# A change to a kernel

A Trainium2 kernel in raw Bass. Each change is traced through the code before it is run; then its result is given, and at the end why.

## The inputs

From the reference program:

~~~python
D_MODEL = 1024
BATCH = 1
SEQ = 1024
DEPTH = 1
N_META = 16
BLOCK = 128
SB_HEADS = 8
SB_HEAD_DIM = 64
SB_WIDTH = SB_HEADS * SB_HEAD_DIM
HG_HEADS = 4
HG_EXPAND = 128
HG_HEAD_DIM = 128
HG_F_WIDTH = HG_HEADS * HG_EXPAND
HG_WIDTH = HG_HEADS * HG_HEAD_DIM
MIX_WIDTH = SB_WIDTH + HG_WIDTH
IN_WIDTH = 3 * SB_WIDTH + 2 * HG_F_WIDTH + 2 * HG_WIDTH
D_FF = -(-8 * D_MODEL // (3 * 256)) * 256
RMS_EPS = 1e-6
kernel_name = "hymba_stickbreak_hgrn2_hybrid"
_drawn_inputs = setup_inputs
def setup_inputs(seed: int = 0) -> dict:
    key = jax.random.key(seed)
    ks = jax.random.split(key, 16)
    f32 = jnp.float32
    nrm = lambda k, shape, s: jax.random.normal(k, shape, f32) * s
    return {
        "x": nrm(ks[0], (BATCH, SEQ, D_MODEL), 1.0),
        "meta_tokens": nrm(ks[1], (N_META, D_MODEL), 1.0),
        "norm1_g": 1.0 + nrm(ks[2], (DEPTH, D_MODEL), 0.02),
        "w_in": nrm(ks[3], (DEPTH, D_MODEL, IN_WIDTH), D_MODEL ** -0.5),
        "sb_norm_g": 1.0 + nrm(ks[4], (DEPTH, SB_WIDTH), 0.02),
        "hg_norm_g": 1.0 + nrm(ks[5], (DEPTH, HG_WIDTH), 0.02),
        "hg_lb_logits": nrm(ks[6], (DEPTH + 1, HG_F_WIDTH), 0.5),
        "w_out": nrm(ks[7], (DEPTH, MIX_WIDTH, D_MODEL), MIX_WIDTH ** -0.5),
        "norm2_g": 1.0 + nrm(ks[8], (DEPTH, D_MODEL), 0.02),
        "w_gate": nrm(ks[9], (DEPTH, D_MODEL, D_FF), D_MODEL ** -0.5),
        "w_up": nrm(ks[10], (DEPTH, D_MODEL, D_FF), D_MODEL ** -0.5),
        "w_down": nrm(ks[11], (DEPTH, D_FF, D_MODEL), D_FF ** -0.5),
        "final_norm_g": 1.0 + nrm(ks[12], (D_MODEL,), 0.02),
    }
def setup_inputs(seed=0):
    import zlib
    import numpy as np
    out = dict(_drawn_inputs(seed))
    spreads = {}
    factors = {'sb_norm_g': 4.888, 'hg_norm_g': 7.726, 'norm2_g': 4.975, 'final_norm_g': 2.889}
    for name, (base, spread) in spreads.items():
        noise = np.random.default_rng([zlib.crc32(name.encode()), seed]).standard_normal(out[name].shape)
        drawn = base * np.exp(spread * noise) if base else spread * noise
        out[name] = __import__('jax').numpy.asarray(drawn.astype(out[name].dtype))
    for name, factor in factors.items():
        out[name] = (out[name] * factor).astype(out[name].dtype)
    return out
~~~

## The kernel

This version passes the check below. Parts that the changes do not touch are left out, as marked.

~~~python
import concourse.bass as bass
from concourse import mybir
from contextlib import ExitStack
F32 = mybir.dt.float32
F32R = mybir.dt.float32r
BF16 = mybir.dt.bfloat16
I32 = mybir.dt.int32
ALU = mybir.AluOpType
ACT = mybir.ActivationFunctionType
P = 128
D = 1024
SEQ = 1024
META = 16
L = SEQ + META
# ... lines 15 to 46 left out
def place_of(n):
    _, b, lo, hi, _, _ = PIECES[n]
    off = OFFSETS.get(b, 0)
    return slice(off + lo, off + hi)
# ... lines 51 to 59 left out
def last_piece(row):
    return max(n for n, pc in enumerate(PIECES) if pc[0] * TT + pc[1] == row)
# ... lines 62 to 66 left out
THIRDS = [slice(0, 352), slice(352, 704), slice(704, L)]
# ... lines 68 to 70 left out
USE = {ju: n for n, ju in enumerate(USES)}
# ... lines 72 to 79 left out
CHUNK_NO = {c[0]: n for n, c in enumerate(CHUNKS)}
# ... lines 81 to 87 left out
for _pair, _fill in enumerate((FIRST_FILL, LATER_FILL, LATER_FILL)):
    for _m, _parts in _fill.items():
        FILL.setdefault(_pair * PER_PAIR + _m, []).extend((5 + _pair, _part) for _part in _parts)
SUMS_AT = {n + 4 - e % 2: e for e, n in enumerate(HALF_ENDS[:7])}
# ... lines 92 to 100 left out
NO = {key: m for m, key in enumerate(PRODUCTS)}
LAST = {n: max(m for m, key in enumerate(PRODUCTS) if key[1] == n) for n in range(CHUNKS_GU)}
# ... lines 103 to 105 left out
OUT_NO = {g: n for n, g in enumerate(OUT_SEQ)}
ADDS = [(t, c // 2) for t, c in OUT_SEQ if c % 2]
ADD_NO = {a: n for n, a in enumerate(ADDS)}
# ... lines 109 to 111 left out
def hybrid_layer(nc, x, meta, norm1_g, w_in, sb_g, hg_g, lb_logits, w_out, norm2_g,
# ... lines 113 to 121 left out
    with ctx:
        def sb(name, shape, dt=F32, stack=ctx):
            return stack.enter_context(nc.sbuf_tensor(name, shape, dt))
# ... lines 125 to 152 left out
        U = UNIT * P
        with ExitStack() as heads:
            mixed = sb("mixed", [P, KT, SEQ], stack=heads)
            bq = sb("bq", [P, 2, SEQ], stack=heads)
# ... lines 157 to 159 left out
            with ExitStack() as hg:
                bk = sb("bk", [P, 2, L], stack=hg)
# ... lines 162 to 168 left out
                qd = {h: sb(f"qd{h}", [P, U], stack=hg) for h in (64, 128)}
                spare = mixed[:, 0:4, :].rearrange("p a b -> p (a b)")
                for n, h in enumerate((2, 4)):
                    kd[h] = spare[:, n * U:(n + 1) * U]
                for n, h in enumerate((1, 2, 4, 8, 16, 32)):
                    qd[h] = spare[:, (2 + n) * U:(3 + n) * U]
# ... lines 175 to 206 left out
        K0, K1 = slice(0, UNIT), slice(UNIT, KT)
        T0, T1 = slice(0, HALF), slice(HALF, SEQ)
# ... lines 209 to 215 left out
        def ring(m):
            k = (m + 8) % RING
            if k < 8:
                c = slice(HALF * (k % 4), HALF * (k % 4) + HALF)
# ... lines 220 to 239 left out
        ps = ctx.enter_context(nc.psum_tensor("ps", [P, 8 * HALF], F32))
        def bank(n, w=HALF, rows=P):
            return ps[0:rows, n * HALF:n * HALF + w]
        X_PARTS = [slice(0, HALF), slice(HALF, SEQ)]
        TOKEN_TILES = [slice(t * P, (t + 1) * P) for t in range(TT)]
        META_COLS = slice(SEQ, L)
        MIX_HG = SB_WIDTH // P
        KEY_HALVES = [slice(0, P // 2), slice(P // 2, P)]
        QUARTERS = [slice(32 * i, 32 * i + 32) for i in range(4)]
# ... lines 249 to 251 left out
        def turned_group(weights, tile, cols, psum, a_hi=act_hi, a_lo=act_lo, steps=range(KT)):
            for k in steps:
                c = slice(k * CW + tile * P, k * CW + tile * P + P)
# ... lines 255 to 259 left out
        def out_part(slot, k0, cols, psum):
            for k in range(UNIT):
                c = slice(k * HALF, (k + 1) * HALF)
# ... lines 263 to 325 left out
        class Norm:
# ... lines 327 to 333 left out
            def cols(self, t, rows):
                return META_COLS if rows == META else bass.ts(t, P)
            def stats(self, act, t, s, rows=P):
                act.wait_ge(self.normed.sem, self.normed.free(t + 1))
                nc.scalar.activation(self.square[0:rows, s], self.src(t, s, rows), ACT.Square,
                                     accum_out=ssq[0:rows, s:s + 1]).then_inc(self.summed.sem, 1)
                act.wait_ge(self.summed.sem, self.summed.done(t + 1))
                nc.scalar.activation(std[0:rows, s:s + 1], ssq[0:rows, s:s + 1], ACT.Sqrt,
                                     scale=1.0 / D, bias=eps[0:rows]).then_inc(self.rooted.sem, 1)
            def high(self, act, t, s, rows=P):
                act.wait_ge(self.turned.sem, self.turned.done(t + 1))
                for b in range(2):
                    src = bank(2 * s + b).rearrange("p (k t) -> p k t", k=4)[:, :, 0:rows]
                    nc.scalar.activation(self.a_hi[:, 4 * b:4 * b + 4, self.cols(t, rows)], src, ACT.Copy)\
                        .then_inc(self.hi.sem, 1)
            def scale(self, dve, t, s, rows=P):
                dve.wait_ge(self.rooted.sem, self.rooted.done(t + 1))
                nc.vector.reciprocal(rstd[0:rows, s:s + 1], std[0:rows, s:s + 1]).then_inc(self.inverted.sem, 1)
                dve.wait_ge(self.inverted.sem, self.inverted.done(t + 1))
                dve.wait_ge(self.turned.sem, self.turned.free(t + 1))
                nc.vector.scalar_tensor_tensor(self.dst[0:rows, s], self.src(t, s, rows), rstd[0:rows, s:s + 1],
                                               gain[0:rows], ALU.mult, ALU.mult).then_inc(self.normed.sem, 1)
            def low(self, dve, t, s, rows=P):
                for b in range(2):
                    dve.wait_ge(self.hi.sem, self.hi.done(2 * t + b + 1))
                    src = bank(2 * s + b).rearrange("p (k t) -> p k t", k=4)[:, :, 0:rows]
                    c = self.cols(t, rows)
# ... lines 361 to 363 left out
            def transposes(self, pe, t, s, rows=P):
                pe.wait_ge(self.normed.sem, self.normed.done(t + 1))
                pe.wait_ge(self.lo.sem, self.lo.free(2 * t + 2))
                for k in range(KT):
                    last = nc.tensor.transpose(bank(2 * s + k // 4)[:, (k % 4) * P:(k % 4) * P + rows],
                                               self.dst[0:rows, s, k * P:(k + 1) * P], ident[0:rows, 0:rows])
# ... lines 370 to 372 left out
        n1 = Norm("n1", lambda t, s, rows: x_in[:, t, :] if t < TT else x_meta[:], x_norm, x_sq, act_hi, act_lo)
        def load_chunk(sp, name):
# ... lines 375 to 384 left out
            else:
                two = {"A": (HGF, HGI), "B": (HGQ, HGG)}[kind] if j < 4 else (SBK, SBV)
                parts = [(dst[:, :, b * P:(b + 1) * P], w_in_v[:, :, c + j % 4 * P:c + (j % 4 + 1) * P])
                         for b, c in enumerate(two)]
            for d, src in parts:
                sp.dma_start(d, src).then_inc(w_came.sem, 16 if len(parts) == 2 else 32)
        CHUNK_HALVES = [slice(0, CHUNK // 2), slice(CHUNK // 2, CHUNK)]
        def copy_part(name, c):
            return nc.scalar.activation(slots[slot_of(name)][0][:, c], w_raw[:, c], ACT.Copy)
        def high_chunk(act, name, free=None, part=None):
# ... lines 395 to 400 left out
            last = copy_part(name, slice(0, CHUNK) if part is None else CHUNK_HALVES[part])
            if part != 0:
                last.then_inc(w_high.sem, 1)
        def low_chunk(dve, name, part=None):
            n, (hi_, lo_) = CHUNK_NO[name], slots[slot_of(name)]
            c = slice(0, CHUNK) if part is None else CHUNK_HALVES[part]
# ... lines 407 to 415 left out
            n = USE[j, u]
            b, par, kind = bank_of(n), j % 2, u.rstrip("012")
            part = 0 if kind == "bm" else int(u[-1])
            cols = THIRDS[part] if kind in "ab" else X_PARTS[part]
            w = cols.stop - cols.start
            steps = range(KT) if piece is None else range(KT // 2 * piece, KT // 2 * (piece + 1))
            if not piece:
                back = 2 if USES[n][0] < 5 else 1
                if n >= back:
                    pe.wait_ge(p_evac.sem, p_evac.done(n - back + 1))
                    if j == 5 and u == "a0":
                        pe.wait_ge(p_evac.sem, p_evac.done(n))
                if u in ("a0", "a1") and 0 < j < 5:
                    pe.wait_ge(g_silu.sem, g_silu.done(2 * j - 1 + part))
                if kind in "ab":
                    pe.wait_ge(w_low.sem, w_low.done(CHUNK_NO["A", j] + 1))
                if kind in "qg":
                    pe.wait_ge(w_low.sem, w_low.done(CHUNK_NO["B", j if j < 4 else j - j % 2] + 1))
            if kind == "a":
                last = turned_group(slots[0], 0, cols, bank(b, w), steps=steps)
            elif kind == "b":
                last = turned_group(slots[0], 1, cols, bank(b, w), steps=steps)
            elif kind == "q":
                last = turned_group(slots[1], 0 if j < 4 else j % 2, cols, bank(b), steps=steps)
            elif kind == "g":
                last = turned_group(slots[1], 1, cols, bank(b), steps=steps)
            elif kind == "bt":
                pe.wait_ge(p_evac.sem, p_evac.done(USE[j, "b2"] + 1))
                for c in range(UNIT):
                    a = part * HALF + c * P
                    last = nc.tensor.transpose(bank(b)[:, c * P:(c + 1) * P], bv[:, par, a:a + P], ident[:])
            else:
                last = nc.tensor.transpose(bank(b, P, META), bv[:, par, META_COLS], ident[:])
            if piece != 0:
                last.then_inc(p_done.sem, 1)
        def evacuate(act, j, u):
            n = USE[j, u]
            b, par, kind = bank_of(n), j % 2, u.rstrip("012")
            part = 0 if kind == "bm" else int(u[-1])
            cols = THIRDS[part] if kind in "ab" else X_PARTS[part]
            w = cols.stop - cols.start
            act.wait_ge(p_done.sem, p_done.done(n + 1))
            if kind == "a" and j < 4:
                nc.scalar.activation(bf[:, par, cols], bank(b, w), ACT.Sigmoid)
                last = nc.scalar.activation(bk[:, par, cols], bank(b, w), ACT.Sigmoid, scale=-1.0)
            elif kind == "a":
                own = min(cols.stop, SEQ) - cols.start
                last = nc.scalar.activation(bf[:, par, META + cols.start:META + cols.start + own],
                                            bank(b, own), ACT.Copy)
                if own < w:
                    last = nc.scalar.activation(bf[:, par, 0:META], bank(b, w)[:, own:], ACT.Copy)
            elif kind in ("b", "bt"):
                last = nc.scalar.activation(bv[:, par, cols], bank(b, w), ACT.Copy)
            elif kind == "bm":
                last = nc.scalar.activation(bv_meta[0:META, par], bank(b, P, META), ACT.Copy)
            elif kind == "q":
                last = nc.scalar.activation(bq[:, par, cols], bank(b), ACT.Copy)
            else:
                if j >= 2 and not part:
                    act.wait_ge(h_mixed.sem, h_mixed.done(2 * (j - 1)))
                if j == 1 and not part:
                    act.wait_ge(n1.normed.sem, n1.normed.done(TT + 1))
                last = nc.scalar.activation(gate_buf[par][:, cols], bank(b), ACT.Sigmoid)
            last.then_inc(p_evac.sem, 1)
        def right(ap, h):
            return ap.rearrange("p (b two j) -> p b two j", two=2, j=h)[:, :, 1, :]
        def unit_scores(pe, n):
            head, half = UNITS[n]
            par = head % 2
            pe.wait_ge(tree.sem, tree.done(8 * n + 8))
            pe.wait_ge(started.sem, started.done(n + 1 if half == 0 else n))
            if n:
                pe.wait_ge(advanced.sem, advanced.done(4 * n))
                pe.wait_ge(o_evac.sem, o_evac.done(n))
                pe.wait_ge(h_root.sem, h_root.done(n))
            if half == 0 and head:
                pe.wait_ge(h_scaled.sem, h_scaled.done(2 * head))
            for c in range(UNIT):
                last = nc.tensor.transpose(bank(6)[:, c * P:(c + 1) * P], kd[128][:, c * P:(c + 1) * P], ident[:])
            last.then_inc(k_turned.sem, 1)
# ... lines 496 to 512 stand in the diff
            pe.wait_ge(k_nat.sem, k_nat.done(n + 1))
            for c in range(UNIT):
                a = (UNIT * half + c) * P
                last = nc.tensor.matmul(bank(6)[:, c * P:(c + 1) * P], kd_nat[:, c * P:(c + 1) * P],
                                        bv[:, head % 2, a:a + P], start=True, stop=True)
            last.then_inc(grown.sem, 1)
        def unit_outputs(pe, n):
            head, half = UNITS[n]
            pe.wait_ge(placed.sem, placed.done(12 * n + 12))
            pe.wait_ge(advanced.sem, advanced.done(4 * n + 3))
            for c in range(UNIT):
                cc, a = slice(c * P, (c + 1) * P), (UNIT * half + c) * P
                nc.tensor.matmul(bank(0)[:, cc], bv[:, head % 2, a:a + P], scores[:, cc], start=True, stop=False)
                last = nc.tensor.matmul(bank(0)[:, cc], state[:, c], qd[128][:, cc], start=False, stop=True)
            last.then_inc(o_done.sem, 1)
        def unit_sums(pe, n):
            pe.wait_ge(h_square.sem, h_square.done(n + 1))
            for c in range(UNIT):
                for rows in QUARTERS:
                    last = nc.tensor.matmul(bank(4)[rows, 2 * P + c:2 * P + c + 1],
                                            (kd_nat, scores)[n % 2][:, c * P + rows.start:c * P + rows.stop],
                                            ones[:, 0:1], start=True, stop=True)
            last.then_inc(h_sum.sem, 1)
        def unit_spread(pe, n):
            pe.wait_ge(h_wide.sem, h_wide.done(n + 1))
            for c in range(UNIT):
                last = nc.tensor.transpose(bank(1 + n % 2)[:, c * P:(c + 1) * P],
                                           (kd_nat, scores)[n % 2][:, c * P:(c + 1) * P], ident[:])
            last.then_inc(h_spread.sem, 1)
        def meta_transpose(pe, head):
            pe.wait_ge(meta_k.sem, meta_k.done(2 * head + 2))
            if head:
                pe.wait_ge(advanced.sem, advanced.done(8 * head))
            nc.tensor.transpose(bank(6, P, META), meta_decay[:, META:], ident[:]).then_inc(meta_turned.sem, 1)
        def meta_growth(pe, head):
            pe.wait_ge(meta_nat.sem, meta_nat.done(head + 1))
            nc.tensor.matmul(bank(6, P), meta_rows[:], bv_meta[0:META, head % 2],
                             start=True, stop=True).then_inc(meta_grown.sem, 1)
        def recurrence_tensor(pe):
            for h in range(-1, HG_HEADS):
                j = h + 1
                if h >= 0:
                    project(pe, j, "a0")
                    unit_scores(pe, 2 * h)
                    project(pe, j, "a1")
                    unit_growth(pe, 2 * h)
                    project(pe, j, "a2")
                    unit_outputs(pe, 2 * h)
                    project(pe, j, "b0")
                    project(pe, j, "b1")
                    unit_sums(pe, 2 * h)
                    project(pe, j, "b2")
                for u in ("bt0", "bt1", "bm"):
                    project(pe, j, u)
                if h >= 0:
                    unit_scores(pe, 2 * h + 1)
                project(pe, j, "q0")
                if h >= 0:
                    unit_growth(pe, 2 * h + 1)
                project(pe, j, "q1")
                if h >= 0:
                    unit_outputs(pe, 2 * h + 1)
                if j < HG_HEADS:
                    meta_transpose(pe, j)
                    project(pe, j, "g0")
                    meta_growth(pe, j)
                if h >= 0:
                    if j == HG_HEADS:
                        project(pe, j + 1, "a0")
                    unit_sums(pe, 2 * h + 1)
                    unit_spread(pe, 2 * h)
                if j < HG_HEADS:
                    project(pe, j, "g1")
                else:
                    project(pe, j + 1, "a1")
                if h >= 0:
                    unit_spread(pe, 2 * h + 1)
            project(pe, HG_HEADS + 1, "a2")
        def recurrence_scalar(act):
            def keys(n):
# ... lines 593 to 611 left out
            for h in range(-1, HG_HEADS):
                j = h + 1
                if h >= 0:
                    keys(2 * h)
# ... lines 616 to 626 left out
                if h >= 0:
                    keys(2 * h + 1)
# ... lines 629 to 646 left out
        def tree_steps(dve, n):
            head, half = UNITS[n]
            cols = X_PARTS[half]
            q, f, k = bq[:, head % 2, cols], bf[:, head % 2, cols], bk[:, head % 2, cols]
# ... lines 651 to 666 left out
            stage(nc.vector.tensor_tensor(qd[1], q, f, ALU.mult), 1)
            nc.vector.tensor_tensor(side(qd[2], 1, 1), side(qd[1], 1, 1), side(f, 1, 0), ALU.mult)
            nc.vector.tensor_copy(side(qd[2], 1, 0), side(qd[1], 1, 0))
            stage(next_total(2), 2)
            for m, h in enumerate(LEVELS[1:]):
# ... lines 672 to 679 left out
                last = nc.vector.tensor_tensor(qd[2 * h][:].rearrange(v, l=2, j=h),
                                               qd[h][:].rearrange(v, l=2, j=h), take, ALU.mult)
# ... lines 682 to 684 left out
        def recurrence_vector(dve):
            def place(n):
# ... lines 687 to 705 left out
                for m, h in enumerate(LEVELS):
                    dst = right(scores[:], h)
# ... lines 708 to 723 left out
            def invert(n):
                dve.wait_ge(h_root.sem, h_root.done(n + 1))
                c = slice(4 * (n % 2), 4 * (n % 2) + 4)
                nc.vector.reciprocal(inv[:, c], root[:, c]).then_inc(h_inv.sem, 1)
            def widen(n):
# ... lines 729 to 731 left out
                c = slice(4 * (n % 2), 4 * (n % 2) + 4)
# ... lines 733 to 743 left out
            def prepare(j):
# ... lines 745 to 748 left out
                nc.vector.tensor_scalar(bk[:, par], bk[:, par], one_minus[:, j:j + 1], None, ALU.mult)\
# ... lines 750 to 757 left out
                nc.vector.tensor_tensor(meta_decay[:, META:], bk[:, par, SEQ:L], meta_decay[:, 0:META],
# ... lines 759 to 805 left out
        def turned_to(q, tiles):
            return probs_t[:, :, 0:tiles * P].rearrange("p h (i q) -> p i h q", q=P)[:, :, :, KEY_HALVES[q]]
        def attention_tensor(pe):
            def score(n):
# ... lines 810 to 821 left out
                for q in QUARTERS:
                    for par in range(2):
                        rows = slice(64 * par, 64 * par + 64)
                        last = nc.tensor.matmul(bank(2 * par + n % 2, w)[q],
                                                bq[rows, kv, b * P + q.start:b * P + q.stop],
                                                bf[rows, kv, lo:hi], start=True, stop=hi < width)
# ... lines 828 to 832 left out
            def turn(n):
# ... lines 834 to 837 left out
                for par in range(2):
                    pe.wait_ge(w_done.sem, 2 * n + par + 1)
                    for i, (col, _) in enumerate(tiles_of(n)):
                        last = [nc.tensor.transpose(turned(q)[:, i, par], probs[rows, par, buf, off + col:off + col + P],
                                                    ident[rows, rows]) for q, rows in enumerate(KEY_HALVES)]
                for ins in last:
                    ins.then_inc(t_done.sem, 1)
            def values(n):
# ... lines 846 to 854 left out
                for i, (_, t) in enumerate(tiles):
# ... lines 856 to 882 left out
        def head_norm_tensor(pe, e, step, psum):
            if step == "sums":
                pe.wait_ge(s_square.sem, s_square.done(e + 1))
                for c in range(UNIT):
                    for rows in QUARTERS:
                        last = nc.tensor.matmul(psum[rows, 2 * c:2 * c + 2],
                                                squares[:, c * P + rows.start:c * P + rows.stop],
# ... lines 890 to 913 left out
        def last_norms_tensor(pe):
            for n, e in enumerate(LAST_HALVES):
# ... lines 916 to 920 left out
        def last_norms_finish(dve):
            dve.wait_ge(av_evac.sem, av_evac.done(8))
            for n, e in enumerate(LAST_HALVES):
# ... lines 924 to 1052 left out
        with nc.Block() as blk:
# ... lines 1054 to 1125 left out
            def _(pool):
# ... lines 1127 to 1145 left out
                for n, h in enumerate(LEVELS):
# ... lines 1147 to 1173 left out
            def _(act):
# ... lines 1175 to 1269 left out
                def high(t):
# ... lines 1271 to 1273 left out
                    for b, k in enumerate((K0, K1)):
# ... lines 1275 to 1280 left out
                def high_t1(t):
                    act.wait_ge(t1_ready.sem, t1_ready.done(t + 1))
                    late = slice(HALF + t * P, HALF + (t + 1) * P)
# ... lines 1284 to 1425 left out
            def _(dve):
# ... lines 1427 to 1465 left out
                def scale(t):
                    r = slice(t % 2, t % 2 + 1)
# ... lines 1468 to 1474 left out
                def low(t):
                    c = slice(t * P, (t + 1) * P)
# ... lines 1477 to 1480 left out
                    for b, k in enumerate((K0, K1)):
# ... lines 1482 to 1487 left out
                def low_t1(t):
                    late = slice(HALF + t * P, HALF + (t + 1) * P)
# ... lines 1490 to 1492 left out
                def low_t(src, hi_, lo_, ready, done, t):
                    c = slice(t * P, (t + 1) * P)
# ... lines 1495 to 1721 left out
            def _(pe):
# ... lines 1723 to 1762 left out
                for n, (t, c) in enumerate(OUT_SEQ):
# ... lines 1764 to 1774 left out
                def product(kind, n, start):
# ... lines 1776 to 1781 left out
                    for k in range(UNIT):
                        c = slice(k * P, (k + 1) * P)
# ... lines 1784 to 1898 left out
def kernel(**inputs):
# ... lines 1900 to 1909 left out
    for i, (shape, dtype) in enumerate(_OUTS):
# ... lines 1911 to 1915 left out
~~~

## The check

Each version is built for the chip and then run in the instruction-level simulator with its race detector on. The run must end, and the outputs must be finite and agree with the reference within bounds. A version can fail by a data race, a semaphore race, a deadlock, NaN or inf, wrong values, a read of memory that it has not written, or a refusal by the build. The simulator fills memory that was never written with NaN and refuses most reads of bytes that still belong to an earlier tile. The race detector takes semaphore waits and drains, with what follows from them, as order. Queue order serves between TensorE's matmuls and transposes, except in the row-tile case below; on another engine it does not order a compute instruction's write after an earlier compute instruction's read, whatever the distance. It also counts as data races, when nothing orders them, two engines on one PSUM bank and 32-partition quadrant, reads included; two matmuls from different row tiles of one tiling mode into one bank and quadrant; and two Pool instructions in which different Q7 cores both read or both write the same 16 partitions, the cores being counted from each operand's start partition. A wait on an engine's compute instruction covers its earlier compute instructions. Most reads of SBUF or PSUM bytes last written under another tensor's name are refused, padding included.

## Change 1, to the kernel above

~~~diff
--- before.py
+++ after.py
@@ -496,17 +496,23 @@
             for c in range(UNIT):
                 cc = slice(half * HALF + c * P, half * HALF + (c + 1) * P)
                 for rows in KEY_HALVES:
-                    nc.tensor.matmul(bank(0)[rows, c * P:(c + 1) * P],
-                                     bk[:, par, cc.start + rows.start:cc.start + rows.stop], bq[:, par, cc],
-                                     start=True, stop=True)
+                    own = slice(cc.start + rows.start, cc.start + rows.stop)
+                    nc.tensor.matmul(bank(0)[rows, c * P + rows.start:c * P + rows.stop], bk[:, par, own],
+                                     bq[:, par, own], start=True, stop=True)
             for l, h in enumerate(LEVELS):
                 for c in range(UNIT):
                     keys = bk[:, par, half * HALF + c * P:half * HALF + (c + 1) * P] if h == 1 else \
                         kd[h][:, c * P:(c + 1) * P]
                     a = (l % 2) * 2 * P + c * (P // 2)
-                    for rows in KEY_HALVES:
-                        last = nc.tensor.matmul(bank(1 + l // 2)[rows, a:a + P // 2], keys[:, rows],
-                                                right(qd[h][:, c * P:(c + 1) * P], h), start=True, stop=True)
+                    queries = right(qd[h][:, c * P:(c + 1) * P], h)
+                    if h == P // 2:
+                        last = nc.tensor.matmul(bank(1 + l // 2)[KEY_HALVES[0], a:a + P // 2],
+                                                keys[:, KEY_HALVES[0]], queries, start=True, stop=True)
+                        continue
+                    for i, rows in enumerate(KEY_HALVES):
+                        own = slice(i * P // (4 * h), (i + 1) * P // (4 * h))
+                        last = nc.tensor.matmul(bank(1 + l // 2)[rows, a + i * P // 4:a + (i + 1) * P // 4],
+                                                keys[:, rows], queries[:, own], start=True, stop=True)
             last.then_inc(scored.sem, 1)
         def unit_growth(pe, n):
             head, half = UNITS[n]
~~~

### Trace

1. Hunk, first part: in `unit_scores`, the base product into `bank(0)` goes from 64 key rows by 128 queries to 64 by 64. The query operand is now `bq[:, par, own]`, and the output columns are `c * P + rows.start` to `c * P + rows.stop`.
   Second part: the level products into `bank(1 + l // 2)` go from 64 output columns to 32 per key half, with `queries[:, own]`. For `h == P // 2` only `KEY_HALVES[0]` is issued, followed by `continue`.
   No wait or increment changes. `last.then_inc(scored.sem, 1)` still hangs on the last product.

2. Base product by hand. With half=0 and c=0, rows 0:64 give own=0:64 and output columns 0:64. Rows 64:128 give own=64:128 and columns 64:128. With half=1 and c=3, cc=896:1024, so the second half has own=960:1024 and columns 448:512. Stationary is 128x64, moving is 128x64 and output is 64x64, so the shapes agree. The blocks no longer written are keys 0:64 by queries 64:128 and the reverse. Are they needed? A same-position product k_i.q_i lies on the diagonal of each 128-block, inside the written blocks. Cross pairs belong to the levels, provided the levels reach 64.

3. Do the levels reach 64? `tree_steps` stages `qd[1]`, then total 2, then one stage for each of `LEVELS[1:]`, which writes `qd[2 * h]`. `tree.done(8 * n + 8)` gives eight stages, that is 1, 2 and six more up to 128. So LEVELS is 1, 2, 4, 8, 16, 32, 64: seven entries. Level 64 covers the pair of left keys 0:64 with right queries 64:128. The base change drops nothing needed.

4. Level products by hand. `right` on 128 columns gives [P, 64/h, h].
   - h=1: own is 0:32 and 32:64 of 64 blocks, so 32 queries each, into a+0:32 and a+32:64.
   - h=8: 128//32=4, so own is 0:4 and 4:8 of 8 blocks, 32 queries each.
   - h=32: own is 0:1 and 1:2, 32 queries each.
   - h=64: one block, taken by the special case. The output is 64 rows by 64 columns, a:a+64.

   Keys 0:64 hold the 2h-blocks whose compressed queries are 0:32, and keys 64:128 those of 32:64. Every useful pair up to h=32 is kept. At h=64 useful keys are only 0:64. The arithmetic selection is right.

5. Are the operands legal? The moving pattern is partition plus two free dims, cut on the block dim. Stationary `keys[:, rows]` is 64 columns, and outputs start at partition 0 or 64. Each output stays inside one bank: for l odd and c=3, a=256+192=448 and the end is 512. This closes by arithmetic.

6. Accumulation bits and tiles. Every product has `start=True, stop=True` with a contraction over 128 partitions. The clear touches bits and not data, as the Trainium skill's PSUM page states, and no group is left open here. There are no different row tiles, because K is 128 throughout. The two key halves are different column tiles with disjoint partitions. No TensorE conflict arises.

7. Ordering with the readers. The waits on `advanced`, `o_evac`, `h_root` and `tree` still precede the products, and `scored` still follows all of them in queue order. The last product is now level 64, c=3, on rows 0:64. TensorE products complete in program order, so its increment covers the earlier ones. No new race follows.

8. What do the unwritten parts hold when read? `unit_outputs` multiplies all 128 rows of `scores`, so the placement must supply zeros in every unused position. The placing lines 688 to 705 and 708 to 723 are mostly left out. What shows is `dst = right(scores[:], h)` for every level, over all 128 partitions, and a Pool loop over LEVELS at line 1146. `placed.done(12 * n + 12)` gives twelve increments per unit. That count fits five bank-wide masked evacuations (banks 0 to 4) plus seven level additions. This is an inference from the count, not a seen line.

9. Banks 0 to 3 under that reading. `Norm.transposes` writes `bank(2 * s + k // 4)` in full for a token tile, which covers banks 0 to 3 if s takes both values. Later `unit_outputs` fills bank 0 and `unit_spread` fills banks 1 and 2. The stale data there is finite under the same name `ps`, and a zero mask removes it. Does a finite leftover spoil the result? A product with 0 does not, so these banks close under a masked read.

10. Bank 4 under that reading. Level 64 is l=6, so `bank(1 + 6 // 2)` = bank 4, with a=0, 64, 128, 192. Columns 0:256 are now written on rows 0:64 only. Before the change rows 64:128 were written too. Which other printed line writes rows 64:128, columns 0:256 of bank 4? `unit_sums` writes only columns `2 * P + c`, 256:260. The norm uses 0 to 3. `unit_scores`, `meta_transpose` and the growths use 6. Projections with `back = 2` alternate over two banks from `bank_of`, which is left out. With 0 to 4 and 6 taken by the units, 5 and 7 remain. So no printed line before unit 0 writes that region, and it still holds the NaN fill.

11. Effect. A full-height masked multiply of bank 4 gives NaN*0 = NaN in rows 64:128. Added into the right columns of `scores`, it reaches `bank(0)` through `matmul(bank(0)[:, cc], bv[...], scores[:, cc], ...)`, which contracts over all rows. A predicated copy would leave the NaN behind, and a read of rows 0:64 alone would avoid it. Neither form is visible. The full-height `dst` and the count of twelve speak for the multiply.

12. Weighing. Index algebra, shapes, waits and accumulation all close. The only exposed place is bank 4, rows 64:128, columns 0:256, whose sole printed writer was removed by the `continue`. Its likely reader is full height, so NaN from never-written PSUM is forecast in unit 0's scores. The reservations are the left-out placing lines and any start-up writer of bank 4.

Verdict before the run: it produces NaN or inf (chance of passing: 30 in 100).

### Result

The version read memory that it had not written, or went out of bounds.

~~~text
RuntimeError: Attempt to read data for psum tensor ps (id: 1) accessed memory that's partially uninitialized
~~~

## Trying a fix

Steps 10 and 11 found this: the partially uninitialized read of `ps` is likely bank 4, rows 64:128, columns 0:256, left unwritten by the `h == P // 2` branch. One write there, by unit 0, is enough, because later units can mask its finite leftover.

~~~diff
--- before.py
+++ after.py
@@ -507,6 +507,7 @@
                     queries = right(qd[h][:, c * P:(c + 1) * P], h)
                     if h == P // 2:
-                        last = nc.tensor.matmul(bank(1 + l // 2)[KEY_HALVES[0], a:a + P // 2],
-                                                keys[:, KEY_HALVES[0]], queries, start=True, stop=True)
+                        for rows in KEY_HALVES[:1 if n else 2]:
+                            last = nc.tensor.matmul(bank(1 + l // 2)[rows, a:a + P // 2],
+                                                    keys[:, rows], queries, start=True, stop=True)
                         continue
                     for i, rows in enumerate(KEY_HALVES):
~~~

Unit 0 again writes both key halves of level 64, the values of the passing kernel, and `scored` still follows the last product. Later units leave finite data under the mask. The remaining risk is banks 0 to 3: their unwritten blocks rest on the transposes of `Norm` having filled them and on masks that the left-out placing lines apply. That reading is likely, so a pass is expected. Chance of passing: 85 in 100.

The patched version passed the check.

The pass confirms that the unwritten bytes behind the refusal were rows 64:128 of the level-64 area in bank 4. It does not show how the left-out placing lines discard leftovers; the cause and the forecast guessed at that, and the patched version was not run on a chip. The patch cures the fault. It gives up four skipped products, in unit 0 only; every other narrowing stays.

## Why change 1 failed

The rule comes from the check: a read may not cover PSUM bytes that were never written, even where the values are to be discarded afterwards. Before the change, the products of each level together wrote both key halves, so every unit wrote all 128 rows of the level-64 area before `scored` was raised. The `h == P // 2` branch writes rows 0:64 only, and a later read of `ps` still spans rows 64:128. That the reader is the placement is inferred, since its lines are left out.

The blocks that the change leaves unwritten in banks 0 to 3 needed no repair, which fits their having been filled earlier, likely by `Norm.transposes`. Bank 4 had no such earlier writer.

On a chip, PSUM keeps an earlier kernel's data, as the Trainium skill's PSUM page states. A multiplying mask would turn a leftover NaN into NaN, while a selection would not. The printed code does not settle which applies.

The trace in hindsight. The trace reached the right bytes but the wrong form of failure. Step 10 named them, and the patched version, which writes only that region in addition, passed.

Step 11, "it reaches `bank(0)` through `matmul(bank(0)[:, cc], bv[...], scores[:, cc], ...)`", is false as the run's course: the read of `ps` was refused before any NaN could travel. Step 12, "NaN from never-written PSUM is forecast in unit 0's scores", fails the same way.

Steps 8 and 11 guessed the form of the placement from a count of twelve. Step 9 rested on the left-out values of s, and step 10 on the left-out `bank_of`. The runs bear out step 10 on which bytes were never written, and they fit what step 9 concluded about banks 0 to 3. They do not settle whether the mask multiplies.

To carry over. When matmul outputs are narrowed to the useful blocks of a PSUM bank, list the bytes no longer written and find an earlier writer for each before the first read that still spans them, starting with the first trip.
